# A change to a kernel

A Trainium2 kernel in Tile. Each change is traced through the code before it is run; then its result is given, and at the end why.

## The inputs

From the reference program:

~~~python
D_MODEL = 1024
BATCH = 1
SEQ = 256
DEPTH = 2
DEC_BATCH = 8
DEC_SEQ = 16
PAST_LEN = 512
CHUNK = 64
Q_BLOCK = 128
EPS = 1e-6
N_AB = (DEPTH + 1) // 2
N_C = DEPTH // 2
D_A = D_MODEL
N_BLK_A = 8
BLK_A = D_A // N_BLK_A
CONV_W = 4
LRU_C = 8.0
H_B = 4
DK_B = D_MODEL // 8
DV_B = D_MODEL // 4
GATE_RANK = 16
GATE_TAU = 16.0
AB_SPLITS = (D_A, D_A, H_B * DK_B, H_B * DK_B, H_B * DV_B, H_B * DV_B, GATE_RANK)
IN_AB = 2 * D_A + 2 * H_B * DK_B + 2 * H_B * DV_B + GATE_RANK
MIX_AB = D_A + H_B * DV_B
H_C = 16
Q_LORA = 384
KV_LORA = 256
NOPE = 64
ROPE = 32
V_HEAD = 64
ROPE_BASE = 10000.0
IN_C = Q_LORA + KV_LORA + ROPE
SM_SCALE = (NOPE + ROPE) ** -0.5
D_FF = -(-8 * D_MODEL // (3 * 256)) * 256
kernel_name = 'hybrid_lru_gla_mla_streaming_step'
F32 = jnp.float32
~~~

The reference program's inputs, by name, type and shape:

~~~text
x_prompt: float32 [1, 256, 1024]
x_sample: float32 [8, 16, 1024]
state_conv_a: float32 [1, 8, 3, 1024]
state_lru_h: float32 [1, 8, 1024]
state_gla_S: float32 [1, 8, 4, 128, 256]
cache_mla_ckv: float32 [1, 8, 512, 256]
cache_mla_kpe: float32 [1, 8, 512, 32]
norm_mix_pre: float32 [2, 1024]
norm_mix_post: float32 [2, 1024]
norm_ffn_pre: float32 [2, 1024]
norm_ffn_post: float32 [2, 1024]
w_in_ab: float32 [1, 1024, 5136]
conv_w_a: float32 [1, 4, 1024]
conv_b_a: float32 [1, 1024]
lru_w_a: float32 [1, 8, 128, 128]
lru_b_a: float32 [1, 1024]
lru_w_x: float32 [1, 8, 128, 128]
lru_b_x: float32 [1, 1024]
lru_lambda: float32 [1, 1024]
gla_w_gate: float32 [1, 16, 512]
gla_b_gate: float32 [1, 512]
gla_norm: float32 [1, 256]
w_out_ab: float32 [1, 2048, 1024]
w_in_c: float32 [1, 1024, 672]
mla_q_norm: float32 [1, 384]
w_uq: float32 [1, 384, 1536]
mla_kv_norm: float32 [1, 256]
w_uk: float32 [1, 256, 16, 64]
w_uv: float32 [1, 256, 16, 64]
w_out_c: float32 [1, 1024, 1024]
ffn_w_gate: float32 [2, 1024, 2816]
ffn_w_up: float32 [2, 1024, 2816]
ffn_w_down: float32 [2, 2816, 1024]
~~~

## The kernel

This version passes the check below. Parts that the changes do not touch are left out, as marked.

~~~python
import math
from contextlib import ExitStack
import concourse.bass as bass
import concourse.tile as tile
from concourse import mybir
F32 = mybir.dt.float32
F32R = mybir.dt.float32r
U8 = mybir.dt.uint8
AF = mybir.ActivationFunctionType
OP = mybir.AluOpType
AX = mybir.AxisListType
P = 128
# ... lines 13 to 16 left out
D = 1024
KD = 8
H_B = 4
H_C = 16
FF = 2816
KF = FF // P
# ... lines 23 to 33 left out
KINDS = ["w"] * N_W1 + ["ct"] + ["ct", "cn"] * (NB - 1) + ["cn"] + ["w"] * N_W2
VEC = {}
_o = 0
for _n, _w in (("mix_pre0", 8), ("mix_post0", 8), ("ffn_pre0", 8), ("ffn_post0", 8),
               ("mix_pre1", 8), ("mix_post1", 8), ("ffn_pre1", 8), ("ffn_post1", 8),
# ... lines 39 to 43 left out
class Ring:
    def __init__(self, pool):
        self.pool, self.turn, self.held, self.n = pool, {}, set(), 0
    def tile(self, tag, n, shape, dt=F32, hold=False):
# ... lines 48 to 50 left out
        turn.append(i)
        self.n += 1
        t = self.pool.tile(list(shape), dt, name=f"{tag}_{self.n}", tag=f"{tag}{i}", bufs=1)
        if hold:
            self.held.add((tag, i))
            def free():
                self.held.discard((tag, i))
                turn.remove(i)
                turn.append(i)
            return t, free
        return t
class Stream:
    RAWS = 3
    PARTS = 3
    def __init__(self, nc, pool, srcs):
        self.nc, self.pool, self.srcs = nc, pool, srcs
        self.raw, self.parts, self.late = {}, {}, []
# ... lines 68 to 73 left out
    def dma(self, cut=0):
# ... lines 75 to 78 left out
        for s in (slice(0, cut), slice(cut, None)) if cut else (slice(None),):
# ... lines 80 to 83 left out
    def split(self, cut=0):
# ... lines 85 to 87 left out
        raw = self.raw.pop(c)
        hi, lo = (self.pool.tile(n, self.PARTS, [P, 2 * NKEY], F32R)[:, 0:BLK[KINDS[c]]] for n in ("whi", "wlo"))
        for s in (slice(0, cut), slice(cut, None)) if cut else (slice(None),):
            self.nc.scalar.activation(hi[:, s], raw[:, s], AF.Copy)
            self.late.append(tuple(x[:, s] for x in (lo, raw, hi.bitcast(F32))))
# ... lines 93 to 96 left out
    def share(self, cols):
        for k, a in enumerate(self.late):
            n = a[0].shape[-1] - cols
            self.nc.gpsimd.tensor_sub(*(x[:, n:] for x in a))
            self.late[k] = tuple(x[:, :n] for x in a)
    def flush(self):
        for a in self.late:
            self.nc.vector.tensor_sub(*a)
        self.late = []
    def fill(self):
        last = len(KINDS) - 1
        while self.n_split <= min(self.cur + self.front, last):
# ... lines 109 to 111 left out
        while self.n_dma < min(self.n_split + self.RAWS, last + 1):
            self.dma()
    def step(self, fill=True):
        self.flush()
        self.parts.pop(self.cur - 1, None)
# ... lines 117 to 119 left out
    def take(self, mat, kt, mt, n=1):
# ... lines 121 to 124 left out
        idx = KINDS[:self.cur].count("w") * W_TILES + self.pos
        for i in range(n):
            self.order.append((idx + i, mat, kt, mt + i))
        s = slice(self.pos * P, (self.pos + n) * P)
# ... lines 129 to 146 left out
def emit(ctx, tc, A, O):
    nc = tc.nc
    v_, s_, g_, pe = nc.vector, nc.scalar, nc.gpsimd, nc.tensor
    cp = ctx.enter_context(tc.tile_pool(name="cp", bufs=1))
    sp = ctx.enter_context(tc.tile_pool(name="sp", bufs=1))
    wp = ctx.enter_context(tc.tile_pool(name="wp", bufs=3))
    tp = ctx.enter_context(tc.tile_pool(name="tp", bufs=2))
    pp = ctx.enter_context(tc.tile_pool(name="pp", bufs=3, space=bass.MemoryType.PSUM))
    ctx.enter_context(tc.manual_schedule())
    uid = [0]
    def nm(s):
        uid[0] += 1
        return f"{s}_{uid[0]}"
    def slot(k, shape, dt=F32, name="sl"):
        return sp.tile(shape, dt, name=nm(name), tag=f"s{k}", bufs=1)
    wr, tr, pr_ = Ring(wp), Ring(tp), Ring(pp)
    def mm(n=T):
        return pr_.tile("mm", 6, [P, 512])[:, 0:n]
    def mm_hold():
        return pr_.tile("mm", 6, [P, 512], hold=True)
    def sd(shape=(P, T)):
        return pr_.tile("sd", 2, shape)
# ... lines 169 to 172 left out
    def acct():
        return tr.tile("acc", 1, [P, T])
    def rt():
        return tr.tile("r", 3, [P, T])
    def small(shape, name, bufs=4):
# ... lines 178 to 191 left out
    S.dma()
    ones = cp.tile([P, P], F32, name="ones")
    g_.memset(ones, 1.0)
    warm = sd()
    for _ in range(12):
        pe.matmul(warm[:, 0:P], ones, ones, start=True, stop=True)
    epsc = cp.tile([P, 1], F32, name="epsc")
    g_.memset(epsc, EPS)
    onec = cp.tile([P, 1], F32, name="onec")
    g_.memset(onec, 1.0)
    ident = cp.tile([P, P], F32, name="ident")
    seg = cp.tile([P, T], F32, name="seg", tag="ca", bufs=1)
    tab = cp.tile([P, T], F32, name="tab")
    sel = cp.tile([P, P], F32, name="sel")
    msk = cp.tile([P, 6, P], U8, name="msk")
    bmk = cp.tile([P, NB], F32, name="bmk")
    past = cp.tile([P, KD, 32], F32, name="past", tag="cb", bufs=1)
    cst = past[:, :, 0:24].rearrange("p c (b w) -> p c b w", w=3)
    h0s = past[:, :, 24:32]
    wgr = slot(16, [96, 512], name="wgr")
    mskf = slot(15, [P, 6, P], name="mskf")
    for t, n in ((wgr, "wgate"), (seg, "c_seg"), (ident, "c_ident"), (mskf, "c_msk"),
                 (past, "past"), (bmk, "c_bm"), (tab, "c_tab"), (sel, "c_sel")):
        nc.sync.dma_start(t, A[n])
    def vc(name, i):
        return vec[:, VEC[name] + i:VEC[name] + i + 1]
    def tables(name):
        s_.preload_act_table_set(name)
    LNEXP = "natural_log_exp_and_others"
    sides = []
    def tick():
        for g in list(sides):
            try:
                next(g)
            except StopIteration:
                sides.remove(g)
    def drain(g):
        while g in sides:
            tick()
    def mm3(out, wl, xr, start, stop):
        pe.matmul(out, wl[0], xr[0], start=start, stop=False)
        pe.matmul(out, wl[1], xr[0], start=False, stop=False)
        pe.matmul(out, wl[0], xr[1], start=False, stop=stop)
    def wide(pss, mat, kt, mt, xs, start, stop):
        for i, n, (wh, wl) in S.take_wide(mat, kt, mt, 4):
            cs = slice(i * P, (i + n) * P)
            for j, ps in enumerate(pss):
                js = slice(j * P, (j + 1) * P)
                pe.matmul(ps[:, cs], xs[0][:, js], wh, start=start and i == 0, stop=False)
                pe.matmul(ps[:, cs], xs[0][:, js], wl, start=False, stop=False)
                pe.matmul(ps[:, cs], xs[1][:, js], wh, start=False, stop=stop and i + n == 4)
    u = [None]
    def uk(kt):
        return u[0][0][:, kt, :], u[0][1][:, kt, :]
    def new_u():
        u[0] = (sp.tile([P, KD, T], F32R, name=nm("uhi"), tag="uhi", bufs=1),
                sp.tile([P, KD, T], F32R, name=nm("ulo"), tag="ulo", bufs=1))
    def split_scaled(hi, lo, src, g):
        s_.activation(hi, src, AF.Copy, scale=g)
        v_.scalar_tensor_tensor(lo, src, g, f(hi), op0=OP.mult, op1=OP.subtract)
    def split(hi, lo, src):
        s_.activation(hi, src, AF.Copy)
        v_.tensor_sub(lo, src, f(hi))
    halves = (slice(0, T // 2), slice(T // 2, T))
    class SumSq:
        def __init__(self, n):
            self.n, self.i, self.acc, self.last = n, 0, None, None
        def add(self, src):
            if self.i == 0:
                self.acc = acct()
                s_.activation(self.acc, src, AF.Square)
            else:
                q = sqt()
                if self.i == self.n - 1:
                    self.last = q
                    for c in halves if self.n == KD else (slice(None),):
                        s_.activation(q[:, c], src[:, c], AF.Square)
                else:
# ... lines 270 to 287 stand in the diff
        for kt in range(kts):
            mm3(ps, S.take(mat, kt, mt), xk(kt), kt == 0, kt == kts - 1)
# ... lines 290 to 304 stand in the diff
        return pss
    def quads(tiles):
        return lambda i: tiles[i // 4][:, i % 4, :]
    def seqs(t):
        return t.rearrange("p (b t) -> p b t", t=NS)
    new_u()
    x_at = quads(xh)
    ss = SumSq(KD)
    S.front = 1
    def prep_x(kt):
        split_scaled(u[0][0][:, kt, :], u[0][1][:, kt, :], x_at(kt), vc("mix_pre0", kt))
        ss.add(x_at(kt))
    xps = [slot(k, [P, 3, LP], name="xp") for k in (1, 2, 3)]
    def xp(i):
        return xps[i // 3][:, i % 3, :]
    def smp(ap, off, n):
        return bass.AP(tensor=ap.tensor, offset=ap.offset + 259 + off, ap=[list(ap.ap[0]), [19, NB], [1, n]])
    def xa_out(i, ps):
        v_.tensor_mul(xp(i)[:, 3:3 + TP], ps[:, 0:TP], r0[:, 0:TP])
        v_.tensor_mul(smp(xp(i), 3, NS), seqs(ps[:, TP:T]), seqs(r0[:, TP:T]))
    done = set()
    tables(LNEXP)
    prep_x(0)
    S.split(W_COLS // 2)
    S.flush()
    pss = proj_group([("zr", 0), ("q", 0), ("q", 1), ("q", 2)], ahead=(lambda kt: kt and prep_x(kt),))
    S.front = 2
    S.fill()
    S.flush()
    r0 = ss.factor(D)
    for i in range(8):
        g_.memset(xp(i)[:, 0:3], 0.0)
        g_.tensor_copy(smp(xp(i), 0, 3), cst[:, i])
    zw = slot(12, [96, T + 512], F32R, name="zw")
    zst, wgs = zw[:, 0:T], zw[:, T:T + 512]
    zf = tmp()
    v_.tensor_mul(zf[:96], pss[0][:96], r0[:96])
    s_.activation(zst, zf[:96], AF.Copy)
    s_.activation(wgs, wgr, AF.Copy)
    v_.tensor_sub(zst[32:64], zf[32:64], f(zst)[32:64])
    v_.tensor_sub(wgs[64:96], wgr[64:96], f(wgs)[64:96])
    qf = slot(13, [P, H_B, T], name="q")
    kf = slot(14, [P, H_B, T], name="k")
    def q_out(i, ps):
        v_.scalar_tensor_tensor(qf[:, i, :], ps, P ** -0.5, r0, op0=OP.mult, op1=OP.mult)
    for i in range(3):
        q_out(i, pss[1 + i])
    late = {}
    IT = 1.0 / 16.0
    at = slot(7, [P, 3, H_B, P], name="at")
    ebl = small([P, H_B, 2], "eblp", 1)
    ebs = small([P, H_B, NB], "ebls", 1)
    def gla():
        bf = slot(0, [P, H_B, T], name="b")
        g_.memset(at, 0.0)
        g_.tensor_copy(msk, mskf)
        def loggate(hs):
            for h in hs:
                ps = sd()
                pe.matmul(ps, wgs[:, h * P:(h + 1) * P], zst, start=True, stop=True)
                lg[h] = (ps, tmp(), tmp())
            yield
            for h in hs:
                ps, ab, mn = lg[h]
                s_.activation(ab, ps, AF.Abs, bias=vc("b_gate", h))
                v_.tensor_scalar(mn, ps, vc("b_gate", h), 0.0, op0=OP.add, op1=OP.min)
            for h in hs:
                s_.activation(lg[h][1], lg[h][1], AF.Exp, scale=-1.0)
                s_.activation(lg[h][1], lg[h][1], AF.Ln, bias=onec)
            yield
            for h in hs:
                ps, ab, mn = lg[h]
                v_.tensor_sub(mn, mn, ab)
                v_.tensor_tensor_scan(bf[:, h, :], seg, mn, 0.0, op0=OP.mult, op1=OP.add)
        lg = {}
        yield from loggate((0, 1))
        yield
# ... lines 382 to 391 left out
        class Level:
            def __init__(self, l):
                self.l = l
                self.jobs = [slice(0, 2)] + ([] if l >= 16 else [slice(2, 3)])
            def prepare(self, X):
                l, self.X = self.l, X
                bv, xv = views(bf, l), views(X, l)
                self.L = (slice(None),) * (3 if l >= 16 else 2) + (0,)
                self.R = (slice(None),) * (3 if l >= 16 else 2) + (1,)
# ... lines 401 to 406 left out
            def exps(self):
                X = self.X[:, :, 0:TP if self.l >= 16 else T]
                s_.activation(X, X, AF.Exp, scale=IT)
# ... lines 410 to 416 left out
            def run(self, js):
                ps = sd([P, js.stop - js.start, H_B, P // 2])
# ... lines 419 to 430 left out
            def store(self, js, ps):
                a, l = at[:, js], self.l
                if l == 64:
                    s_.activation(a[0:64, :, :, 64:128], ps[0:64], AF.Copy)
                elif l == 32:
                    s_.activation(a[0:32, :, :, 32:64], ps[0:32, :, :, 0:32], AF.Copy)
                    s_.activation(a[64:96, :, :, 96:128], ps[64:96, :, :, 32:64], AF.Copy)
# ... lines 438 to 442 left out
        class Diag(Level):
            def __init__(self):
                self.l, self.jobs = 0, range(3)
            def run(self, j):
                ps = sd([P, H_B, P])
                for h in range(H_B):
                    js = slice(j * P, (j + 1) * P)
# ... lines 450 to 453 left out
        class Keys:
            jobs = range(3)
            def prepare(self, X):
                self.X = X
                late["kdT"] = slot(8, [P, 3, H_B, P], name="kdT")
                late["qe"] = slot(9, [P, 3, H_B, P], name="qe")
                g_.memset(late["qe"][:, 1:3], 0.0)
                for kv, bv, n, l in zip(segv(X), segv(bf), (2, NB), (P, NS)):
                    g_.tensor_sub(kv, bv[:, :, :, l - 1:l].to_broadcast([P, H_B, n, l]), bv)
            def exps(self):
                s_.activation(self.X, self.X, AF.Exp, scale=IT)
            def weight(self):
                v_.tensor_mul(self.X, self.X, kf)
            def run(self, j):
                ps = sd([P, H_B, P])
# ... lines 469 to 471 left out
            def store(self, j, ps):
                s_.activation(late["kdT"][:, j], ps, AF.Copy)
        class Queries:
# ... lines 475 to 477 left out
            def exps(self):
                s_.activation(self.E, bf[:, :, P:T], AF.Exp, scale=IT)
                bp, bs = segv(bf)
                s_.activation(ebl, bp[:, :, :, P - 1], AF.Exp, scale=IT)
                s_.activation(ebs, bs[:, :, :, NS - 1], AF.Exp, scale=IT)
            def weight(self):
                E, qe = self.E, late["qe"]
# ... lines 485 to 495 left out
        while pend or ready or nb < len(items):
# ... lines 497 to 499 left out
            while ready and len(pend) < 2:
                it, j = ready.pop(0)
                pend.append((it, j, it.run(j)))
# ... lines 503 to 519 left out
    sides.append(side_gla)
    q_out(3, proj("q", 3))
    for i in range(4):
        v_.tensor_mul(kf[:, i, :], proj("k", i), r0)
    done.add("k")
    r0c = small([P, 3], "r0c", 1)
    for j in range(3):
        ps = mm(P)
# ... lines 528 to 531 left out
    da, de, ds2, dp = (small([P, 8], "dk") for _ in range(4))
    s_.activation(da, lam, AF.Abs)
    s_.activation(de, da, AF.Exp, scale=-1.0)
    v_.tensor_scalar(da, de, 2.0, None, op0=OP.add)
# ... lines 536 to 543 left out
    g_.tensor_scalar(dp, dp, 2.0, None, op0=OP.mult)
# ... lines 545 to 550 left out
    def lru():
        cvo = small([P, KD, 9, 3], "cvo", 1)
        lho = small([P, KD, 9], "lho", 1)
        rr = [slot(k, [P, 4, T], name="rr") for k in (15, 12)]
        ii = [slot(16, [P, 4, T], name="ii"), None]
        def conv(c):
# ... lines 557 to 560 left out
            for dst, src in segs:
                s_.activation(dst, src(0), AF.Identity, scale=vc("conv_w", c), bias=vc("conv_b", c))
# ... lines 563 to 565 left out
        def cut(c):
            cs = slice(c % 4, c % 4 + 2)
            s_.activation(xch[:, cs], xc[c // 4][:, cs], AF.Copy)
            g_.tensor_sub(xcl[:, cs], xc[c // 4][:, cs], f(xch)[:, cs])
        def gates(c):
            x = xch[:, c % 4], xcl[:, c % 4]
            for mat, dst, bn in (("ga_w", rr, "b_a"), ("gx_w", ii, "b_x")):
                ps = mm()
# ... lines 574 to 599 left out
        for g in range(2):
# ... lines 601 to 603 left out
            for i in range(4):
                c = 4 * g + i
                s_.activation(aa[:, i, :], rr[g][:, i, :], AF.Exp, scale=dec[:, 0, c:c + 1])
                s_.activation(e2[:, i, :], rr[g][:, i, :], AF.Exp, scale=dec[:, 1, c:c + 1])
                s_.activation(rr[g][:, i, :], rr[g][:, i, :], AF.Tanh, scale=dec[:, 2, c:c + 1])
                if i % 2:
                    v_.scalar_tensor_tensor(e2[:, i - 1:i + 1], e2[:, i - 1:i + 1], 1.0, rr[g][:, i - 1:i + 1],
# ... lines 611 to 638 left out
    def states():
        while "chunks" not in done:
            yield
        kdT, qe = late["kdT"], late["qe"]
        sqs = small([P, 3, H_B], "osq", 1)
        on = {}
# ... lines 645 to 654 left out
        def scale(j):
            for h in range(H_B):
                v_.tensor_scalar(on[j][:, h, :], on[j][:, h, :], sqs[:, j, h:h + 1], None, op0=OP.mult)
        def otrans(j):
            for hf in range(2):
                ps = sd([P, 4, P])
# ... lines 661 to 663 left out
                s_.activation(oT[hf][:, :, j * P:(j + 1) * P], ps, AF.Copy)
        def grow(product):
            res = []
            for hp in range(2):
                ps = sd([P, 2, 256])
                for k in (2 * hp, 2 * hp + 1):
                    product(ps[:, k % 2, :], k)
                res.append(ps)
# ... lines 672 to 678 left out
        def mask_keys(i):
            h, b0 = i // 2, 4 * (i % 2)
            kdb = [tmp([P, 4, P], F32R) for _ in range(2)]
# ... lines 682 to 685 left out
        def value_parts(h):
# ... lines 687 to 689 left out
            else:
                hi, lo = (cp.tile([P, 256], F32R, name=nm("sv"), tag=t, bufs=1) for t in ("kper", "cnl"))
# ... lines 692 to 696 left out
        on[2] = on_s[:, 0:4]
        kh, kl = on_s[:, 4:6].rearrange("p a c -> p (a c)").rearrange("p (h c) -> p h c", h=H_B), kdT[:, 2]
        s_.activation(kh.bitcast(F32R), kl, AF.Copy)
# ... lines 700 to 702 left out
        while vt[0] is None:
# ... lines 704 to 706 left out
        for i in range(2 * H_B):
            h, b0 = i // 2, 4 * (i % 2)
            while vt[h // 2] is None:
# ... lines 710 to 719 left out
            st = s0t.pop(i)
# ... lines 721 to 726 left out
            if i % 2 == 0 and h < H_B - 1 and vt[(h + 1) // 2] is not None:
# ... lines 728 to 746 left out
        while hl[1] is None:
# ... lines 748 to 751 left out
        on[0] = slot(13, [P, H_B, 256], name="on")
        on[1] = slot(14, [P, H_B, 256], name="on")
        banks = [mm_hold() for _ in range(2)]
# ... lines 755 to 758 left out
        for hp in range(2):
            s_.activation(S1[:, 2 * hp:2 * hp + 2, :], gs[hp], AF.Copy)
# ... lines 761 to 763 left out
        banks = [mm_hold() for _ in range(2)]
# ... lines 765 to 780 left out
        s_.activation(sqs, sqs, AF.Ln, scale=1.0 / 256, bias=epsc)
        s_.activation(sqs, sqs, AF.Exp, scale=-0.5)
        for j in range(6):
            yield
            if j < 3:
                scale(j)
# ... lines 787 to 790 left out
    for i in range(8):
        xa_out(i, proj("xa", i))
        done.add(("xa", i))
    for hf in range(2):
        held = [mm_hold() for _ in range(3)]
        vps = [t for t, _ in held]
        for kt in range(KD):
            wide(vps, "v", kt, 4 * hf, uk(kt), kt == 0, kt == KD - 1)
            if kt % 2:
                tick()
        vt[hf] = slot(17 + hf, [P, 3, 512], name="v")
        for j in range(3):
            v_.tensor_scalar(vt[hf][:, j, :], vps[j], r0c[:, j:j + 1], None, op0=OP.mult)
            held[j][1]()
    sg = [slot(k, [P, 4, T], name="sg") for k in (1, 2)]
    for i in range(8):
        ps = proj("gb", i)
        v_.tensor_mul(sg[i // 4][:, i % 4, :], ps, r0)
    for i in range(8):
        ps = proj("ga", i)
        z = sqt()
        v_.tensor_mul(z, ps, r0)
        if i % 2 == 0:
            z0 = z
            if i == 0:
                assert "sqrt" in done
                for t in sg:
                    s_.activation(t, t, AF.Silu)
            continue
        if i == 1:
            drain(side_lru)
            yah = [slot(k, [P, 4, T], F32R, name="yah") for k in (10, 15)]
            yal = [slot(5, [P, 4, T], F32R, name="yal")]
            yah_at, yal_at, hl_at = quads(yah), quads(yal), quads(hl)
        if i == 5:
            while "sample" not in done:
                tick()
            yal.append(slot(3, [P, 4, T], F32R, name="yal"))
        for z in (z0, z):
            s_.activation(z, z, AF.Gelu_apprx_tanh)
        for k, z in ((i - 1, z0), (i, z)):
            v_.tensor_mul(z, z, hl_at(k))
            split(yah_at(k), yal_at(k), z)
    def post(pss, m0, ss, yg, gname):
        for i, ps in enumerate(pss):
            ss.add(ps)
            s_.activation(yg(m0 + i), ps, AF.Copy, scale=vc(gname, m0 + i))
    ybs = {}
    def yb(i):
        if i == 0:
            tables(LNEXP)
            done.add("gelu")
        if i < 7:
            tick()
            return
        if not ybs:
            assert side_states not in sides
            ybs["h"] = quads([slot(k, [P, 4, T], F32R, name="ybh") for k in (7, 8)])
            ybs["l"] = quads([slot(k, [P, 4, T], F32R, name="ybl") for k in (9, 0)])
            hres.extend(slot(k, [P, 4, T], name="h") for k in (13, 14))
            for k in range(2):
                nc.sync.dma_start(hres[k], A["x"][:, 4 * k:4 * k + 4])
        kt = i - 7
        if kt < 8:
            y = sg[kt // 4][:, kt % 4, :]
            v_.scalar_tensor_tensor(y, oT[kt // 4][:, kt % 4, :], vc("g_norm", kt % 2), y, op0=OP.mult, op1=OP.mult)
            s_.activation(ybs["h"](kt), y, AF.Copy)
        if 0 < kt < 9:
            v_.tensor_sub(ybs["l"](kt - 1), sg[(kt - 1) // 4][:, (kt - 1) % 4, :], f(ybs["h"](kt - 1)))
    def mixk(kt):
        return (yah_at(kt), yal_at(kt)) if kt < 8 else (ybs["h"](kt - 8), ybs["l"](kt - 8))
    yg = quads([slot(k, [P, 4, T], name="yg") for k in (17, 18)])
    ss = SumSq(KD)
    hres = []
    h_at = quads(hres)
    post(proj_group([("out_ab", m) for m in range(4)], mixk, range(16), ahead=(yb,)), 0, ss, yg, "mix_post0")
    for m in range(4, 8):
        post([proj("out_ab", m, mixk, 16)], m, ss, yg, "mix_post0")
    def residual(yg, r, gpre):
# ... lines 870 to 880 stand in the diff
        def add(kt):
            for c in (slice(None),) if kt else halves:
                v_.tensor_add(h_at(kt)[:, c], h_at(kt)[:, c], yg(kt)[:, c])
        def prep(kt):
            for c in (slice(None),) if kt else halves:
                split_scaled(u[0][0][:, kt, c], u[0][1][:, kt, c], h_at(kt)[:, c], vc(gpre, kt))
            if kt == 0:
                add(1)
            ss.add(h_at(kt))
        return (first, second, prep), ss
    def ffn(layer, yg_in, r_in, yslots):
        steps, ss = residual(yg_in, r_in, f"ffn_pre{layer}")
        ah = {}
        def act(fk):
            q = fk // 4
            if q not in ah:
                ah[q] = (slot(q, [P, 4, T], F32R, name="ah"), slot(6 + q, [P, 4, T], F32R, name="al"))
            return ah[q][0][:, fk % 4, :], ah[q][1][:, fk % 4, :]
        def evac(fk, pg, pu, r):
            z, w = tmp(), tmp()
            v_.tensor_mul(z, pg, r)
            s_.activation(z, z, AF.Silu)
            v_.tensor_mul(w, pu, r)
            def rest():
# ... lines 905 to 916 stand in the diff
            rest = [evac(fk, pg, proj(f"fu{layer}", fk), r)]
        rest[0]()
        tables(LNEXP)
        yg = quads([slot(k, [P, 4, T], name="yg") for k in yslots])
# ... lines 921 to 929 stand in the diff
    ckv_s = slot(3, [P, 2 * T + NKEY], name="ckv")
    ckv = ckv_s[:, 0:2 * T].rearrange("p (c t) -> p c t", c=2)
    ckr = slot(4, [P, 2, 2, T], F32R, name="ckr")
    kst = slot(5, [P, 4, TP], name="keys")
    kper = cp.tile([P, T], F32, name="kper", tag="kper", bufs=1)
    amr = cp.tile([P, T], F32R, name="amr", tag="ca", bufs=1)
    idr = cp.tile([P, P], F32R, name="idr")
# ... lines 937 to 944 stand in the diff
        sq_q.add(cq[:, i, :])
        split_scaled(cqh[:, i, :], cql[:, i, :], cq[:, i, :], vc("q_norm", i))
    fk = rt()
    v_.tensor_mul(fk, tab, r2)
    kt_ = tmp()
# ... lines 950 to 963 stand in the diff
    qp = slot(8, [P, NQ, TP], name="qp")
    qs_a = slot(9, [P, 12, P], name="qs")
    qs_b = tmp([P, 4, P])
    def q_smp(h0, n):
        return qs_a[:, h0:h0 + n, :] if h0 < 12 else qs_b[:, h0 - 12:h0 - 12 + n, :]
# ... lines 969 to 979 stand in the diff
    s_.activation(amr, am, AF.Copy)
    s_.activation(idr, ident, AF.Copy)
    g_.dma_start(O["ckv"], ckv)
    g_.dma_start(O["kpe"], kper[0:32, :])
    for i in range(4):
        g_.tensor_copy(kst[64:128, i, :], kper[64:128, 0:TP])
    for h in range(3, 5):
        queries(h, mm())
    def ckt(ct):
        return ckr[:, 0, ct, 0:TP], ckr[:, 1, ct, 0:TP]
    vp = [slot(6 + j, [P, D], name="vp") for j in range(2)]
    for hf in range(2):
        vps = [mm(512) for _ in range(2)]
        for ct in range(2):
            wide(vps, "uv", ct, 4 * hf, ckt(ct), ct == 0, ct == 1)
        for j in range(2):
            s_.activation(vp[j][:, hf * 512:(hf + 1) * 512], vps[j], AF.Copy)
    oh = [slot(k, [P, 4, T], F32R, name="oh") for k in (12, 15)]
    ol = [slot(k, [P, 4, T], F32R, name="ol") for k in (16, 17)]
    oh_at, ol_at = quads(oh), quads(ol)
    prb = slot(11, [P, 4, T], name="pr")
    ptb = slot(18, [P, 4, T], name="pt")
    pair = {}
    def a_keys(hp, ps):
        for ct in range(2):
            mm3(ps, S.take("uk", ct, hp), ckt(ct), ct == 0, ct == 1)
        for e in range(2):
            s_.activation(kst[0:64, (2 * hp + e) % 4, :], ps[64 * e:64 * e + 64], AF.Copy)
    def a_score(h, ps):
        q, k = qp[:, h % NQ, :], kst[:, h % 4, :]
        pe.matmul(ps, idr, amr, start=True, stop=False)
        pe.matmul(ps[:, 0:P], q[:, 0:P], k[:, 0:P], start=False, stop=False)
        pe.matmul(ps[:, P:T], q[:, P:TP], k, start=False, stop=True)
        mx = small([P, 3], "mx")
        v_.reduce_max(mx, ps.rearrange("p (a b) -> p a b", b=P), axis=AX.X)
        v_.tensor_max(mx[:, 1:2], mx[:, 1:2], mx[:, 2:3])
        v_.tensor_scalar(mx[:, 0:2], mx[:, 0:2], -SM_SCALE, None, op0=OP.mult)
        pr = prb[:, h % 4, :]
        l = small([P, 2], "sl")
        s_.activation(pr[:, 0:P], ps[:, 0:P], AF.Exp, scale=SM_SCALE, bias=mx[:, 0:1], accum_out=l[:, 0:1])
        s_.activation(pr[:, P:T], ps[:, P:T], AF.Exp, scale=SM_SCALE, bias=mx[:, 1:2], accum_out=l[:, 1:2])
        return l
    def a_norm(h, l):
        pr = prb[:, h % 4, :]
        v_.reciprocal(l, l)
        v_.tensor_scalar(pr[:, 0:P], pr[:, 0:P], l[:, 0:1], None, op0=OP.mult)
        v_.tensor_scalar(pr[:, P:T], pr[:, P:T], l[:, 1:2], None, op0=OP.mult)
    def a_trans(h):
        ps = sd()
        for i in range(3):
            pe.transpose(ps[:, i * P:(i + 1) * P], prb[:, h % 4, i * P:(i + 1) * P], ident)
        s_.activation(ptb[:, h % 4, :], ps, AF.Copy)
    def a_value(h):
        e, pt = h % 2, ptb[:, h % 4, :]
        ps = pair[h // 2][64 * e:64 * e + 64]
        va, vb = vp[0][:, h * 64:h * 64 + 64], vp[1][:, h * 64:h * 64 + 64]
        pe.matmul(ps[:, 0:P], va, pt[:, 0:P], start=True, stop=True)
        pe.matmul(ps[:, P:TP], va, pt[:, P:TP], start=True, stop=False)
        pe.matmul(ps[:, P:TP], vb, pt[:, TP:T], start=False, stop=True)
        if e:
            hi, lo = oh_at(h // 2), ol_at(h // 2)
            s_.activation(hi[:, 0:TP], pair[h // 2], AF.Copy)
            v_.tensor_sub(lo[:, 0:TP], pair.pop(h // 2), f(hi)[:, 0:TP])
    tables("exp_and_others")
    QL = 8 * P
    wuk = []
    qlu = [sp.tile([P, 3, QL], F32R, name=nm("ql"), tag=t, bufs=1) for t in ("uhi", "ulo")]
    qlp = {}
    for i, key in enumerate([(p_, ct, hg) for hg in range(2) for p_ in range(2) for ct in range(2)][:6]):
        qlp[key] = qlu[i // 3][:, i % 3]
    def by_head(t, h0):
        return t.rearrange("p (b h t) -> p h b t", h=8, t=NS)[:, h0:h0 + 4]
    def bt(ps):
        return ps.rearrange("p (h b t) -> p h b t", h=4, t=NS)
    def latent(ps, hq, ct):
        for i in range(4):
            h = 4 * hq + i
# ... lines 1057 to 1059 left out
        s_.activation(hi, bt(ps), AF.Copy)
# ... lines 1061 to 1064 left out
    def rows(b):
        return slice(32 * (b // 2), 32 * (b // 2) + 32)
    def new_at(b):
        return slice(0, NS) if b % 2 else slice(PAST, NKEY)
    def past_at(b):
        return slice(NS, NKEY) if b % 2 else slice(0, PAST)
    def b_load(b):
        nc.sync.dma_start(krb[b % 2][:, past_at(b)], A["ckpe"][b])
    def b_new(b):
        ns = slice(TP + b * NS, TP + (b + 1) * NS)
        c = N_W1 + max(2 * b - 1, 0)
        if c in S.raw:
            pairs = [(S.raw[c], ckv)]
# ... lines 1078 to 1081 left out
        g_.tensor_copy(krb[b % 2][:, new_at(b)], kper[0:96, ns])
    def b_keys(b):
        k, kr = kpb[0:96, b % 2], krb[b % 2]
        s_.activation(k, kr, AF.Copy)
        g_.tensor_sub(k[64:96], kr[64:96], f(k)[64:96])
    class Sample:
        def __init__(self, b):
            self.b, self.sc, self.mx, self.l = b, {}, {}, {}
            self.pr = [tmp([P, NS + NKEY]) for _ in range(2)]
# ... lines 1091 to 1093 left out
        def score(self, hg, hi, lo, between=None):
            b = self.b
            bs = slice(b * P, (b + 1) * P)
            ks = [x.rearrange("p (c k) -> p c k", c=2) for x in (hi, lo)]
            self.sc[hg] = [mm(HK) for _ in range(2)]
            for e, sc in enumerate(self.sc[hg]):
                if e and between:
                    between()
                es = slice(e * HK, (e + 1) * HK)
# ... lines 1103 to 1113 left out
        def soft(self, hg):
            mx, l, pr = self.mx[hg], small([P, 2], "sls"), self.pr[hg]
            o = NS * (self.b % 2)
            for e in range(2):
                s_.activation(pr[:, o + e * HK:o + (e + 1) * HK], self.sc[hg][e], AF.Exp, scale=SM_SCALE,
# ... lines 1119 to 1125 left out
        def trans(self, hg):
            ps, c0 = sd([P, 4, P]), 32 * (self.b % 2)
            for kt in range(4):
                pe.transpose(ps[:, kt], self.pr[hg][:, c0 + kt * P:c0 + (kt + 1) * P], ident)
            s_.activation(pt_hi[:, 0:4, hg], ps, AF.Copy)
            v_.tensor_sub(pt_lo[:, 0:4, hg], ps, f(pt_hi)[:, 0:4, hg])
        def trans_rest(self):
            self.trans(1)
            r, c0 = rows(self.b), PAST * (1 - self.b % 2)
            ps = mm(256).rearrange("p (h t) -> p h t", h=2)
            for hg in range(2):
                pe.matmul(ps[r, hg], self.pr[hg][:, c0:c0 + 32], ident, start=True, stop=True)
            s_.activation(pt_hi[r, 4], ps[r], AF.Copy)
            v_.tensor_sub(pt_lo[r, 4], ps[r], f(pt_hi)[r, 4])
        def value(self, hi, lo):
            r = rows(self.b)
            self.o = mm(512).rearrange("p (c t) -> p c t", c=2)
            ch, cl = (x.rearrange("p (k c) -> p k c", c=256) for x in (hi, lo))
            for ct in range(2):
                cs = slice(ct * P, (ct + 1) * P)
                for kt in range(4):
                    x = tuple(z[:, kt].rearrange("p h t -> p (h t)") for z in (pt_hi, pt_lo))
                    mm3(self.o[:, ct], (ch[:, kt, cs], cl[:, kt, cs]), x, kt == 0, False)
                x = tuple(z[r, 4].rearrange("p h t -> p (h t)") for z in (pt_hi, pt_lo))
                mm3(self.o[:, ct], (cnew[0][r, cs], cnew[1][r, cs]), x, False, True)
        def out(self, i):
            h0, n = ((0, 6), (6, 6), (12, 4))[i]
            bs = slice(self.b * NS, (self.b + 1) * NS)
            src = self.o.rearrange("p c (h t) -> p h c t", t=NS)[:, h0:h0 + n]
            s_.activation(olat[i][:, 0:n, :, bs], src, AF.Copy)
    def w_load(k):
        n = min(6, H_C - 6 * k)
        wuk.append(slot(k, [P, n, 256], name="wuk"))
        nc.sync.dma_start(wuk[-1], A["wukT"][:, 6 * k:6 * k + n])
    Q_TICKS = [t for t in range(H_C) if t not in (6, 11)]
    L_TICKS = (13, 14, 15, 16, 17, 18)
# ... lines 1162 to 1169 left out
    def rope(ps, hq):
        pe.matmul(ps, sel, q_smp(4 * hq, 4), start=True, stop=True)
        hi = by_head(qst[hq // 2][0:96], 4 * (hq % 2))
        s_.activation(hi, bt(ps[:96]), AF.Copy)
        return lambda: v_.tensor_sub(hi[32:64], bt(ps[32:64]), f(hi)[32:64])
    units = [u for hq in range(4) for u in ((latent, hq, 0), (latent, hq, 1), (rope, hq))]
    def unit(ps=None):
        fn, *args = units.pop(0)
        return fn(mm(512) if ps is None else ps, *args)
    for t in range(-1, H_C + 4):
        if t % 2:
            if t + 1 < H_C:
                a_keys((t + 1) // 2, mm(TP))
            pair[(t - 3) // 2] = mm(TP)
        ps = mm(512)
        if nq < H_C and t in Q_TICKS:
            queries(nq, ps[:, 0:T])
# ... lines 1187 to 1190 left out
        rest = unit(ps) if t in L_TICKS else None
        if 0 <= t - 2 < H_C:
            a_trans(t - 2)
        if 0 <= t - 1 < H_C:
            a_norm(t - 1, ls.pop(t - 1))
        if 0 <= t - 3 < H_C:
            a_value(t - 3)
        if 0 <= t < H_C:
            ls[t] = a_score(t, mm())
        if rest:
            rest()
# ... lines 1202 to 1208 left out
    ps = sd([P, 256])
    for ct in range(2):
        pe.transpose(ps[:, ct * P:(ct + 1) * P], ckv[:, ct, TP:T], ident)
    split(cnew[0], cnew[1], ps)
    qst.append(slot(18, [P, QL], F32R, name="qst"))
    cur = Sample(0)
    parts = S.chunk("ct", fill=False)
    unit()()
    unit()()
    cur.score(0, *parts)
    unit()()
    cur.top(0)
    unit()()
    unit()()
    unit()()
    cur.soft(0)
    cur.norm(0)
    assert not units
    olat = [slot(0, [P, 6, 2, P], name="olat"), slot(1, [P, 6, 2, P], name="olat"),
            slot(8, [P, 6, 2, P], name="olat")]
    wu = slot(11, [P, 3, 512], name="wuv")
    wuv = [[olat[2][:, 4:6].rearrange("p a b c -> p (a b c)"), wu[:, 0]], [wu[:, 1], wu[:, 2]]]
    for hq in range(2):
        for ct in range(2):
            nc.sync.dma_start(wuv[ct][hq], A["wuv"][ct][:, hq * 512:(hq + 1) * 512])
    pt_hi = slot(9, [P, 5, 2, P], F32R, name="pt_hi")
    pt_lo = slot(2, [P, 5, 2, P], F32R, name="pt_lo")
    prev = None
    for b in range(NB + 1):
        if b + 1 < NB:
            b_new(b + 1)
        if prev:
            cur = Sample(b) if b < NB else None
            if cur:
                parts = S.chunk("ct", fill=False)
            prev.trans(0)
            if cur:
                cur.score(0, *parts, between=prev.trans_rest)
            else:
                prev.trans_rest()
        S.fill()
        S.share(HALF)
        if b + 1 < NB:
            b_keys(b + 1)
        if b + 2 < NB:
            b_load(b + 2)
        if cur and prev:
            cur.top(0)
        if cur:
            cur.score(1, *parts)
        if cur and prev:
            cur.soft(0)
        S.flush()
        if cur:
            cur.top(1)
            cur.soft(1)
            if prev:
                cur.norm(0)
        if prev:
            prev.value(*S.chunk("cn", fill=False))
        if cur:
            cur.norm(1)
        if prev:
            S.fill()
            S.share(HALF)
            for i in range(3):
                prev.out(i)
        S.flush()
        prev = cur
    for hq in range(2):
        ps = mm(512)
        for i in range(8):
            h = 8 * hq + i
            e = h % 2
            for ct in range(2):
                pe.matmul(ps[64 * e:64 * e + 64, (i // 2) * P:(i // 2 + 1) * P], wuv[ct][hq][:, i * 64:i * 64 + 64],
                          olat[h // 6][:, h % 6, ct, :], start=(ct == 0), stop=(ct == 1))
        hi, lo = oh[hq][:, :, TP:T], ol[hq][:, :, TP:T]
        ps = ps.rearrange("p (a t) -> p a t", t=P)
        s_.activation(hi, ps, AF.Copy)
        v_.tensor_sub(lo, ps, f(hi))
    tables(LNEXP)
    yg = quads([slot(k, [P, 4, T], name="yg") for k in (2, 9)])
# ... lines 1292 to 1298 stand in the diff
                  ((v_, 6, whole), (v_, 7, slice(0, cut)), (g_, 7, slice(cut, T)))):
        for e, kt, c in tiles:
            e.tensor_mul(yg(kt)[:, c], yg(kt)[:, c], r[:, c])
        for e, kt, c in tiles:
            e.tensor_add(h_at(kt)[:, c], h_at(kt)[:, c], yg(kt)[:, c])
            (s_ if e is g_ else nc.sync).dma_start(O["y"][:, kt, c], h_at(kt)[:, c])
    assert S.cur == len(KINDS) - 1, (S.cur, len(KINDS))
    return S.order
def _pack(inputs):
    import numpy as np
    def a(n):
        return np.asarray(inputs[n])
    f32 = np.float32
    t = {}
    x = np.concatenate([a("x_prompt").reshape(TP, D), a("x_sample").reshape(NB * NS, D)], 0)
    t["x"] = np.ascontiguousarray(x.T.reshape(KD, P, T).transpose(1, 0, 2))
    def cols(w):
        return np.asarray(w).reshape(-1, P).T
    vecs = []
    for l in range(2):
        for n in ("norm_mix_pre", "norm_mix_post", "norm_ffn_pre", "norm_ffn_post"):
            vecs.append(cols(a(n)[l]))
    vecs += [cols(a("conv_w_a")[0]), cols(a("conv_b_a")[0]), cols(a("lru_b_a")[0]), cols(a("lru_b_x")[0]),
             cols(a("lru_lambda")[0]), cols(a("gla_b_gate")[0]), cols(a("gla_norm")[0]),
             cols(a("mla_q_norm")[0]), cols(a("mla_kv_norm")[0])]
    t["vec"] = np.ascontiguousarray(np.concatenate(vecs, 1))
    past = np.concatenate([a("state_conv_a")[0].reshape(NB, 3, KD, P).transpose(3, 2, 0, 1).reshape(P, KD, 24),
                           a("state_lru_h")[0].reshape(NB, KD, P).transpose(2, 1, 0)], 2)
    t["past"] = np.ascontiguousarray(past)
    t["S0"] = np.ascontiguousarray(a("state_gla_S")[0].reshape(2, 4, H_B, P, 256).transpose(2, 0, 3, 1, 4)).reshape(
        2 * H_B, P, 4, 256)
    wg = np.zeros((96, 512), f32)
    for o in (0, 32, 64):
        wg[o:o + 16] = a("gla_w_gate")[0]
    t["wgate"] = wg
    mats = {}
    w = a("w_in_ab")[0]
    o = 0
    for n, s in (("xa", D), ("ga", D), ("q", 512), ("k", 512), ("v", D), ("gb", D), ("z", 16)):
        mats[n] = w[:, o:o + s]
        o += s
    z = np.zeros((D, P), f32)
    for o in (0, 32, 64):
        z[:, o:o + 16] = mats["z"]
    mats["zr"] = z
    mats["ga_w"] = a("lru_w_a")[0].reshape(D, P)
    mats["gx_w"] = a("lru_w_x")[0].reshape(D, P)
    mats["out_ab"] = a("w_out_ab")[0]
    w = a("w_in_c")[0]
    mats["cq"], mats["ckv"] = w[:, :384], w[:, 384:640]
    swap = np.concatenate([np.arange(16, 32), np.arange(16)])
    kp = np.zeros((D, P), f32)
    kp[:, 64:96] = w[:, 640:672]
    kp[:, 96:128] = w[:, 640:672][:, swap]
    mats["kpe"] = kp
    w = a("w_uq")[0].reshape(384, H_C, 96)
    mats["uq"] = np.concatenate([w, w[:, :, 64:][:, :, swap]], 2).reshape(384, H_C * P)
    mats["uv"] = a("w_uv")[0].reshape(256, D)
    mats["uk"] = a("w_uk")[0].reshape(256, D)
    mats["out_c"] = a("w_out_c")[0]
    for l in range(2):
        mats[f"fg{l}"], mats[f"fu{l}"], mats[f"fd{l}"] = (
            a("ffn_w_gate")[l], a("ffn_w_up")[l], a("ffn_w_down")[l])
    t["wuv"] = np.ascontiguousarray(mats["uv"].reshape(2, P, D))
    wk = np.zeros((P, H_C, 256), f32)
    wk[:64] = a("w_uk")[0].transpose(2, 1, 0)
    t["wukT"] = wk
    c = a("cache_mla_ckv")[0]
    ct = np.zeros((NB, P, 2, NKEY), f32)
    cp = c.transpose(0, 2, 1).reshape(NB, 2, P, PAST).transpose(0, 2, 1, 3)
    ct[0::2, ..., :PAST], ct[1::2, ..., NS:] = cp[0::2], cp[1::2]
    t["cT"] = ct.reshape(NB, P, 2 * NKEY)
    t["cN"] = np.ascontiguousarray(c.reshape(NB, 4, P, 256).transpose(0, 2, 1, 3)).reshape(NB, P, W_COLS)
    t["ckpe"] = np.ascontiguousarray(np.tile(a("cache_mla_kpe")[0].transpose(0, 2, 1), (1, 3, 1)))
    t["c_ident"] = np.eye(P, dtype=f32)
    s = np.arange(P)
    ms = []
    for l in (16, 8, 4, 2, 1):
        same = (s[:, None] // (2 * l)) == (s[None, :] // (2 * l))
        ms.append(same & (s[:, None] % (2 * l) < l) & (s[None, :] % (2 * l) >= l))
    ms.append(s[:, None] == s[None, :])
    t["c_msk"] = np.ascontiguousarray(np.stack(ms, 1)).astype(f32)
    sg = np.ones((P, T), f32)
# ... lines 1382 to 1386 left out
    cs, sn = np.cos(ang), np.sin(ang)
    tb = np.ones((P, T), f32)
    tb[64:80], tb[80:96] = cs, cs
# ... lines 1390 to 1398 left out
_OUTS = {"y": (P, KD, T), "conv": (P, KD, 9, 3), "lruh": (P, KD, 9), "pS": (P, H_B, 256),
         "sS": (2 * H_B, P, 4, 256), "ckv": (P, 2, T), "kpe": (32, T)}
# ... lines 1401 to 1403 left out
    for idx, mat, kt, mt in tiles:
# ... lines 1405 to 1407 left out
def _unpack(r):
    import numpy as np
    y = r["y"].transpose(2, 1, 0).reshape(T, D)
    cv = r["conv"].transpose(2, 3, 1, 0).reshape(9, 3, D)
    lh = r["lruh"].transpose(2, 1, 0).reshape(9, D)
    ck = r["ckv"].transpose(2, 1, 0).reshape(T, 256)
    kp = r["kpe"].T
    sS = r["sS"].reshape(H_B, 2, P, 4, 256).transpose(1, 3, 0, 2, 4).reshape(NB, H_B, P, 256)
    outs = (y[:TP].reshape(1, TP, D), y[TP:].reshape(NB, NS, D),
            cv[0].reshape(1, 1, 3, D), lh[0].reshape(1, 1, D), r["pS"].transpose(1, 0, 2)[None, None],
            ck[:TP].reshape(1, 1, TP, 256), kp[:TP].reshape(1, 1, TP, 32),
            cv[1:].reshape(1, NB, 3, D), lh[1:].reshape(1, NB, D), sS[None],
# ... lines 1420 to 1439 left out
~~~

## The check

Each version is built for the chip and then run in the instruction-level simulator with its race detector on. The run must end, and the outputs must be finite and agree with the reference within bounds. A version can fail by a data race, a semaphore race, a deadlock, NaN or inf, wrong values, a read of memory that it has not written, or a refusal by the build. The simulator fills memory that was never written with NaN and refuses most reads of bytes that still belong to an earlier tile. Tile gives a tile its slot at its first write; tiles of one tag take their slots in the order in which the code first writes them, while other ready work may be reordered; a deadlock over slots is found when the kernel is built.

## Change 1, to the kernel above

~~~diff
--- before.py
+++ after.py
@@ -270,18 +270,19 @@
                     s_.activation(q, src, AF.Square)
                     g_.tensor_add(self.acc, self.acc, q)
             self.i += 1
-        def factor(self, count):
+        def factor(self, count, psum=False):
             pss = [(sd(), c) for c in (halves if count == D else (slice(None),))]
             for ps, c in pss:
                 pe.matmul(ps[:, c], ones, self.acc[:, c], start=True, stop=False)
             for ps, c in pss:
                 pe.matmul(ps[:, c], ones, self.last[:, c], start=False, stop=True)
             r = rt()
+            to = mm() if psum else r
             for ps, c in pss:
                 s_.activation(r[:, c], ps[:, c], AF.Ln, scale=1.0 / count, bias=epsc)
             for _, c in pss:
-                s_.activation(r[:, c], r[:, c], AF.Exp, scale=-0.5)
-            return r
+                s_.activation(to[:, c], r[:, c], AF.Exp, scale=-0.5)
+            return to
     def proj(mat, mt, xk=None, kts=KD, side=True):
         xk = xk or uk
         ps = mm()
@@ -290,15 +291,19 @@
         if side:
             tick()
         return ps
-    def proj_group(mts, xk=None, kts=range(KD), ahead=()):
+    def proj_group(mts, xk=None, kts=range(KD), ahead=(), idle=0, late=None):
         xk = xk or uk
         pss = [mm() for _ in mts]
+        for _ in range(idle):
+            pe.matmul(pss[0][:, 0:P], ones, ones, start=True, stop=True)
         kts = list(kts)
         n = len(ahead)
         for i in range(-n, len(kts)):
             for k, fn in enumerate(ahead):
                 if 0 <= i + n - k < len(kts):
                     fn(kts[i + n - k])
+            if late and i == len(kts) - 1:
+                late()
             if i >= 0:
                 for (mat, mt), ps in zip(mts, pss):
                     mm3(ps, S.take(mat, kts[i], mt), xk(kts[i]), i == 0, i == len(kts) - 1)
@@ -870,11 +875,8 @@
         new_u()
         ss = SumSq(KD)
         def first(kt):
-            if kt:
-                g_.tensor_mul(yg(kt), yg(kt), r)
-            else:
-                for c in halves:
-                    v_.tensor_mul(yg(kt)[:, c], yg(kt)[:, c], r[:, c])
+            for c in (slice(None),) if kt else halves:
+                v_.tensor_mul(yg(kt)[:, c], yg(kt)[:, c], r[:, c])
         def second(kt):
             if kt != 1:
                 add(kt)
@@ -905,12 +907,16 @@
                 v_.tensor_mul(z, z, w)
                 split(*act(fk), z)
             return rest
-        g0 = proj_group([(f"fg{layer}", 0), (f"fu{layer}", 0), (f"fg{layer}", 1), (f"fu{layer}", 1)],
-                        ahead=steps)
-        r = ss.factor(D)
-        tables("silu_and_others")
-        rest = [evac(0, g0[0], g0[1], r), evac(1, g0[2], g0[3], r)]
-        for fk in range(2, KF):
+        rr = []
+        def late():
+            rr.append(ss.factor(D))
+            tables("silu_and_others")
+        g0 = proj_group([(f"f{w}{layer}", i) for i in range(3) for w in "gu"], ahead=steps, idle=IDLE, late=late)
+        r = rr[0]
+        rest = [evac(i, g0[2 * i], g0[2 * i + 1], r) for i in range(2)]
+        rest.pop(0)()
+        rest.append(evac(2, g0[4], g0[5], r))
+        for fk in range(3, KF):
             pg = proj(f"fg{layer}", fk)
             for fn in rest:
                 fn()
@@ -921,9 +927,10 @@
         ss = SumSq(KD)
         for m in range(8):
             post([proj(f"fd{layer}", m, act, KF)], m, ss, yg, f"ffn_post{layer}")
-        return yg, ss.factor(D)
-    yg, r = ffn(0, yg, ss.factor(D), (12, 15))
-    steps, ss = residual(yg, r, "mix_pre1")
+        return yg, ss
+    IDLE = 12
+    yg, ss = ffn(0, yg, ss.factor(D, psum=True), (12, 15))
+    steps, ss = residual(yg, ss.factor(D, psum=True), "mix_pre1")
     cq = slot(0, [P, 3, T], name="cq")
     cqh = slot(1, [P, 3, T], F32R, name="cqh")
     cql = slot(2, [P, 3, T], F32R, name="cql")
@@ -937,8 +944,10 @@
     cnew = cp.tile([P, 256], F32R, name="cnh", tag="cb", bufs=1), cp.tile([P, 256], F32R, name="cnl", tag="cnl", bufs=1)
     am = slot(16, [P, T], name="am")
     nc.sync.dma_start(am, A["c_am"])
-    pss = proj_group([("cq", 0), ("cq", 1), ("cq", 2), ("kpe", 0)], ahead=steps)
-    r2 = ss.factor(D)
+    rr = []
+    pss = proj_group([("cq", 0), ("cq", 1), ("cq", 2), ("kpe", 0), ("ckv", 0), ("ckv", 1)], ahead=steps,
+                     idle=IDLE, late=lambda: rr.append(ss.factor(D)))
+    r2 = rr[0]
     sq_q = SumSq(3)
     for i in range(3):
         v_.tensor_mul(cq[:, i, :], pss[i], r2)
@@ -950,14 +959,8 @@
     v_.tensor_mul(kt_, pss[3], fk)
     sq_k = SumSq(2)
     for i in range(2):
-        ps = proj("ckv", i)
-        v_.tensor_mul(ckv[:, i, :], ps, r2)
+        v_.tensor_mul(ckv[:, i, :], pss[4 + i], r2)
         sq_k.add(ckv[:, i, :])
-    fq = sq_q.factor(384)
-    v_.tensor_mul(fq, fq, tab)
-    ps = sd()
-    pe.matmul(ps, sel, kt_, start=True, stop=True)
-    s_.activation(kper, ps, AF.Copy)
     def cqk(kt):
         return cqh[:, kt, :], cql[:, kt, :]
     NQ = 6
@@ -969,11 +972,19 @@
     def queries(h, ps):
         for kt in range(3):
             mm3(ps, S.take("uq", kt, h), cqk(kt), kt == 0, kt == 2)
+        q_out(h, ps)
+    def q_out(h, ps):
         v_.tensor_mul(qp[:, h % NQ, :], ps[:, 0:TP], fq[:, 0:TP])
         v_.tensor_mul(q_smp(h, 1)[:, 0, :], ps[:, TP:T], fq[:, TP:T])
+    pss = proj_group([("uq", h) for h in range(3)], cqk, range(3))
+    fq = sq_q.factor(384)
+    rk = sq_k.factor(256)
+    ps = sd()
+    pe.matmul(ps, sel, kt_, start=True, stop=True)
+    s_.activation(kper, ps, AF.Copy)
+    v_.tensor_mul(fq, fq, tab)
     for h in range(3):
-        queries(h, mm())
-    rk = sq_k.factor(256)
+        q_out(h, pss[h])
     for i in range(2):
         v_.scalar_tensor_tensor(ckv[:, i, :], ckv[:, i, :], vc("kv_norm", i), rk, op0=OP.mult, op1=OP.mult)
         split(ckr[:, 0, i, :], ckr[:, 1, i, :], ckv[:, i, :])
@@ -1292,7 +1303,8 @@
     ss = SumSq(KD)
     for m in range(8):
         post([proj("out_c", m, lambda i: (oh_at(i), ol_at(i)))], m, ss, yg, "mix_post1")
-    yg, r = ffn(1, yg, ss.factor(D), (12, 15))
+    yg, ss = ffn(1, yg, ss.factor(D, psum=True), (12, 15))
+    r = ss.factor(D)
     whole, cut = slice(0, T), T // 2
     for tiles in (((v_, 0, whole), (v_, 1, whole), (g_, 2, whole)),
                   ((v_, 3, whole), (v_, 4, whole), (g_, 5, whole)),
~~~

### Trace

1. Hunks in order.
- `factor` gains `psum`; the Exp result can go to `to = mm()`, a bank of the six-slot "mm" ring.
- `proj_group` gains `idle` (matmuls into `pss[0]`) and `late` (called at the last trip).
- `first` moves from `g_` to `v_` for kt>0.
- `ffn` groups six outputs instead of four; `factor` moves inside the group; three evacs follow.
- `ffn` returns `ss`; `IDLE = 12`; two callers pass a PSUM `r`.
- The cq/kpe/ckv group becomes six wide.
- fq and rk move behind a three-wide uq group; `q_out` is redefined.
- The last `ffn` call takes PSUM `r` in and SBUF `r` out.

2. Operand legality. `s_.activation(to[:, c], r[:, c], AF.Exp, scale=-0.5)` writes fp32 to PSUM, which ScalarE may do. Readers of that `r` are `v_.tensor_mul(yg(kt)[:, c], yg(kt)[:, c], r[:, c])`: one SBUF and one PSUM input, within the limit the Trainium skill gives on its PSUM page. GpSimd no longer reads it. The final `(g_, 2, whole)` uses `r = ss.factor(D)`, in SBUF. Legal.

3. Names. `late` in `ffn` is local and does not disturb emit's dict `late`. `rr` is bound before its closure runs. `q_out` is rebound after both old uses, and `fq` is bound before the new `q_out` is called. `ss` in `late` is still residual's `ss`, because `ss = SumSq(KD)` comes after the group. At i=7 `late` runs; `prep` has index kt = i+1, so prep(7) ran at i=6 and `self.last` is set. These close.

4. The idle matmuls write `pss[0][:, 0:P]`, then mm3 at kt=0 with `start=True` overwrites. No residue remains in the sum.

5. Temporaries. Evacs 0 and 1 hold four `tmp` tiles; `rest.pop(0)()` ends evac 0 before evac 2 takes two more. The peak stays at four, as before.

6. Ring "acc" has one slot. `sq_k.add` writes a new acc before `sq_q.factor` reads the old one. Does that lock? The Square of sq_k waits for the PE matmul on sq_q.acc, which now follows nine uq takes. A chunk holds W_COLS/128 = 1024/128 = 8 tiles (the cN reshape gives 4·256 columns), so nine tiles touch two chunks. With `S.front = 2`, both were split on the scalar queue before the Square. PE therefore reaches the factor and the Square is released. The old code had the same order with eight takes between; this shows only that a slot wait on a later-coded reader is not itself a failure. What matters is whether the engines' queues form a cycle.

7. PSUM banks. `mm` draws from six tags, "mm0" to "mm5", with bufs=1, and Ring rotates them by `turn.remove(i)`/`turn.append(i)`; the selecting lines 48 to 50 are left out, but nothing is held at this point. Let `to` in `factor(D, psum=True)` take slot X. No other `mm()` comes between it and `pss = [mm() for _ in mts]` in ffn. The six tiles take X+1, X+2, X+3, X+4, X+5 and X. Thus `pss[5]` (fu0, tile 2) has the slot of `r`, which is live.

8. When is `r` last read? In `proj_group`, n=3:
- i=-3: first(0).
- i=-2: first(1), second(0).
- i=-1: first(2), second(1), prep(0).
- i=0: first(3), second(2), prep(1), then six takes. The sixth makes the first write of `pss[5]`.
- i=1: first(4), second(3), prep(2), takes 7–12.
- i=2: first(5), second(4), prep(3), takes 13–18.
- i=3: first(6), second(5), prep(4), takes 19–24.
- i=4: first(7), second(6), prep(5).

So the sixth take's matmul must wait until first(7) has read `r`, four trips later. TensorE starts and completes its matmuls in program order, so every later matmul sits behind it.

9. Can Vector reach first(7) without PE? Vector's earlier items include the `scalar_tensor_tensor` of prep(4), which needs `f(hi)` from the ScalarE activation of prep(4). What precedes that activation on the scalar queue? A weight-chunk split.

Let c be the chunk holding the sixth take's tile. The step from c to c+1 comes at most eight takes later, so by take 14, in trip i=2, before prep(4). Lines 117 to 119 of `step` are left out; the printed `fill` splits while `self.n_split <= min(self.cur + self.front, last)`. With front 2 it splits chunk c+3 there.

`split` takes `whi` and `wlo` from a ring with PARTS = 3, so c+3 takes the slots of c. `self.nc.scalar.activation(hi[:, s], raw[:, s], AF.Copy)` then waits for all matmuls that read chunk c, the sixth take's among them.

10. The cycle: PE's fu0 tile 2, kt 0 waits for Vector first(7). Vector first(7) stands behind prep(4)'s subtract. That waits for ScalarE's hi(4), which stands behind the split of c+3. The split waits for PE's matmul on chunk c. ScalarE and VectorE queues are strict FIFO on the Trainium skill's PSUM page.

Does another chunk offset break it? If the sixth take is the last of c, the step comes at take 7, still before prep(4). If it is the first, the step comes at take 14, still before prep(4). Every offset closes the ring.

11. What could open it: the builder moving first(7) forward, which needs only yg(7) and `r`. The kernel enters `tc.manual_schedule()`, which points to code order per engine; its exact freedom is not shown. The last printed setting of `S.front` is 2.

12. Remaining places. The cq/kpe/ckv group repeats the shape: `residual(yg, ss.factor(D, psum=True), ...)`, with `pss[5]` (ckv 1) on the slot of `r`. The second ffn repeats it too. In the uq part, rt's three slots turn as r2, fk, fq, then rk in r2's slot, after r2's last read in the ckv loop. The sel matmul's `sd` waits only for fq's Ln. Weight order follows `S.take`, since `S.order` is recorded and packed from it. No value error is seen.

13. Weighing: values, names and operand rules hold. The one fault is the seventh bank wanted from six, with `r` live across the first write of `pss[5]`, closed into a cycle by the weight splits. Under code-order queues it is certain; it would be met in the first ffn, most likely at the build. A builder that moves ready work past it would let the kernel pass. The forecast is a deadlock.

Verdict before the run: it deadlocks (chance of passing: 35 in 100).

### Result

The version deadlocked.

~~~text
DeadlockException: Deadlock detected!
Tile mm_131_3022 (needed by I-3076, InstMatmult from kernel.py::232) is waiting for a slot of tag 'mm2' of pool 'pp' (bufs=1); all of that tag's slots are held by mm_125_3010.
Tile whi_190_3092 (needed by I-3094, InstActivation from kernel.py::91) is waiting for a slot of tag 'whi2' of pool 'wp' (bufs=1); all of that tag's slots are held by whi_181_2939.
Tile wraw_192_3095 (needed by I-3096, InstDMACopy from kernel.py::80) is waiting for a slot of tag 'wraw2' of pool 'wp' (bufs=1); all of that tag's slots are held by wraw_183_2942.
If the tiles on a line above must be live at the same time, raise bufs= for their tag or give some of them another tag.
  line 1448, in kernel: nc, order = _build(t)
  line 1441, in _build: with tile.TileContext(nc) as tc:
~~~

## Trying a fix

Steps 7 to 10 found this. `mm_125_3010` is `to`, holding `mm2`; `mm_131_3022`, six draws later, is `pss[5]`, first written by I-3076. `whi_190_3092`, waiting for `whi_181_2939`, is the split. `sd` suits `to`: its next draw comes in `late`, after `first(7)`.

~~~diff
--- before.py
+++ after.py
@@ -278,5 +278,5 @@
                 pe.matmul(ps[:, c], ones, self.last[:, c], start=False, stop=True)
             r = rt()
-            to = mm() if psum else r
+            to = sd() if psum else r
             for ps, c in pss:
                 s_.activation(r[:, c], ps[:, c], AF.Ln, scale=1.0 / count, bias=epsc)
~~~

All six "mm" banks are then free for the group, in both ffn calls and the cq group, and the total stays at eight. `to` follows the first half's sum in its "sd" slot, after that sum's Ln. The next `factor` already needs `prep(7)`, hence `first(7)`, so its wait adds no cycle. The remaining risk is the one "acc" slot across the nine uq takes, which the two chunks split ahead should cover. Chance of passing: 87 in 100.

The patched version passed the check.

The run confirms that this one line lets the check pass; the patched version was not run on a chip. It cures the fault, keeps every hunk and adds no order that the next `factor` did not already need. It gives up one "sd" slot until `first(7)`. Which "sd" slot `to` gets, and the two chunks split ahead, rest on left-out lines. The same line serves all three groups.

## Why change 1 failed

The rule, from the message and the code: a slot of `bufs=1` is free only after its tile's last access, so where the engines' queues keep code order, as under `tc.manual_schedule()`, that access must not depend on work queued behind the waiting write. Before the change two things kept this: `r` lay in SBUF, in a ring of three, and the group opened four tiles of the six.

On a chip. The build stops while the instructions are being ordered, so no program exists and nothing reaches a chip.

The trace in hindsight. The forecast before the first run, a deadlock, was right, and steps 7 to 10 decided it.

The result settles step 11's doubt: no reordering by the builder opened the cycle. Steps 7 and 9 rested on the left-out slot choice and `step` lines, and the message agrees with both. It does not name the group; the first `ffn` is likely. Step 12's repeats, in the second `ffn` and the cq group, were not run separately; the patched version mends them through the same line. Its pass also bears out step 6, that the wait on the one "acc" slot closes no cycle.

To carry over. When a change puts a long-lived value in a rotating ring of one-buffer tags, or opens more tiles of the ring while such a value is live, count the value's own tile and the tiles opened until its last read. If the count passes the ring's size, follow whether that reader sits behind the blocked write, directly or through the other engines' queues.
